# A change to a kernel

A Trainium2 kernel in raw Bass. Each change is traced through the code before it is run; then its result is given, and at the end why.

## The inputs

From the reference program:

~~~python
D_MODEL = 1024
BATCH = 1
SEQ = 256
DEPTH = 4
CHUNK = 64
Q_BLOCK = 128
N_MIXERS = 3
RMS_EPS = 1e-6
NEG_INF = -1e30
SB_HEADS = 16
SB_HEAD_DIM = 64
MLA_HEADS = 16
MLA_NOPE = 64
MLA_ROPE = 32
MLA_V = 64
MLA_Q_RANK = 384
MLA_KV_RANK = 256
ROPE_THETA = 10000.0
SWA_Q_HEADS = 16
SWA_KV_HEADS = 4
SWA_HEAD_DIM = 64
SWA_WINDOW = 128
SWA_WINDOW_CHUNKS = SWA_WINDOW // CHUNK
SWA_KEYS = SWA_WINDOW_CHUNKS * CHUNK
REL_BUCKETS = 32
REL_MAX_DIST = 128
FFN_HIDDEN = -(-8 * D_MODEL // (3 * 256)) * 256
N_SB = (DEPTH + 2) // 3
N_MLA = (DEPTH + 1) // 3
N_SWA = DEPTH // 3
kernel_name = 'interleaved_stickbreak_mla_swa_sink_trunk'
_drawn_inputs = setup_inputs
def setup_inputs(seed: int = 0) -> dict:
    key = jax.random.key(seed)
    ks = iter(jax.random.split(key, 32))
    def w(shape, fan_in):
        return jax.random.normal(next(ks), shape, jnp.float32) * fan_in ** -0.5
    def gain(shape):
        return 1.0 + 0.02 * jax.random.normal(next(ks), shape, jnp.float32)
    def small(shape, s=0.02):
        return s * jax.random.normal(next(ks), shape, jnp.float32)
    D = D_MODEL
    swa_qkv_w = (SWA_Q_HEADS + 2 * SWA_KV_HEADS) * SWA_HEAD_DIM
    return {
        'x': jax.random.normal(next(ks), (BATCH, SEQ, D), jnp.float32),
        'attn_norm': gain((DEPTH, D)),
        'ffn_norm': gain((DEPTH, D)),
        'final_norm': gain((D,)),
        'rel_bias': small((REL_BUCKETS, SWA_Q_HEADS), 0.5),
        'sb_w_qkv': w((N_SB, D, 3 * SB_HEADS * SB_HEAD_DIM), D),
        'sb_w_o': w((N_SB, SB_HEADS * SB_HEAD_DIM, D), SB_HEADS * SB_HEAD_DIM),
        'mla_w_down': w((N_MLA, D, MLA_Q_RANK + MLA_KV_RANK + MLA_ROPE), D),
        'mla_q_norm': gain((N_MLA, MLA_Q_RANK)),
        'mla_kv_norm': gain((N_MLA, MLA_KV_RANK)),
        'mla_w_uq': w((N_MLA, MLA_Q_RANK, MLA_HEADS * (MLA_NOPE + MLA_ROPE)), MLA_Q_RANK),
        'mla_w_ukv': w((N_MLA, MLA_KV_RANK, MLA_HEADS * (MLA_NOPE + MLA_V)), MLA_KV_RANK),
        'mla_w_o': w((N_MLA, MLA_HEADS * MLA_V, D), MLA_HEADS * MLA_V),
        'swa_w_qkv': w((N_SWA, D, swa_qkv_w), D),
        'swa_b_qkv': small((N_SWA, swa_qkv_w)),
        'swa_sinks': small((N_SWA, SWA_Q_HEADS), 0.5),
        'swa_w_o': w((N_SWA, SWA_Q_HEADS * SWA_HEAD_DIM, D), SWA_Q_HEADS * SWA_HEAD_DIM),
        'swa_b_o': small((N_SWA, D)),
        'ffn_w_gate': w((DEPTH, D, FFN_HIDDEN), D),
        'ffn_w_up': w((DEPTH, D, FFN_HIDDEN), D),
        'ffn_w_down': w((DEPTH, FFN_HIDDEN, D), FFN_HIDDEN),
    }
def setup_inputs(seed=0):
    import zlib
    import numpy as np
    out = dict(_drawn_inputs(seed))
    spreads = {}
    factors = {'final_norm': 9.047,
     'mla_q_norm': 8.0,
     'mla_kv_norm': 8.0,
     'swa_b_qkv': 21.956,
     'swa_sinks': 64.0,
     'swa_b_o': 22.312,
     'rel_bias': 6.766}
    for name, (base, spread) in spreads.items():
        noise = np.random.default_rng([zlib.crc32(name.encode()), seed]).standard_normal(out[name].shape)
        drawn = base * np.exp(spread * noise) if base else spread * noise
        out[name] = __import__('jax').numpy.asarray(drawn.astype(out[name].dtype))
    for name, factor in factors.items():
        out[name] = (out[name] * factor).astype(out[name].dtype)
    return out
~~~

## The kernel

This version passes the check below. Parts that the changes do not touch are left out, as marked.

~~~python
import math
from collections import namedtuple
from contextlib import ExitStack
import numpy as np
import concourse.bass as bass
from concourse import mybir
FP32 = mybir.dt.float32
FP32R = mybir.dt.float32r
BF16 = mybir.dt.bfloat16
ALU = mybir.AluOpType
ACT = mybir.ActivationFunctionType
AX_X = mybir.AxisListType.X
P = 128
D = 1024
SEQ = 256
DEPTH = 4
CHUNK = 64
HEADS = 16
HD = 64
KT = D // P
PAIRS = KT // 2
FFN = -(-8 * D // (3 * 256)) * 256
FFN_CHUNKS = FFN // 256
# ... lines 24 to 31 left out
REL_BUCKETS = 32
SB_V_BANKS = ((4, 5), (2, 3))
KV_TILE, ROT_TILE, Q_TILE = 0, 2, 3
MLA_DOWN_BANKS = (4, 5, 3)
# ... lines 36 to 42 stand in the diff
SPLIT_SLOTS = 3
SB_UNITS, MLA_UNITS, SWA_UNITS, FFN_UNITS = 16, 12, 10, 3 * FFN_CHUNKS
MIXER_UNITS = [SB_UNITS, MLA_UNITS, SWA_UNITS, SB_UNITS]
MIXER_BASE = [sum(MIXER_UNITS[:i]) + i * FFN_UNITS for i in range(DEPTH)]
FFN_BASE = [MIXER_BASE[i] + MIXER_UNITS[i] for i in range(DEPTH)]
UNITS = FFN_BASE[-1] + FFN_UNITS
NORMS = 2 * DEPTH + 1
PIECES = [(u, c * UNIT // n, (c + 1) * UNIT // n) for u, n in enumerate((4, 4, 2)) for c in range(n)]
LOOPED = [(FFN_CHUNKS - 3) // 2] * (DEPTH - 1) + [(FFN_CHUNKS - 3) // 2 - 1]
C_IDENT, C_NEGTRI, C_NEGONE, C_ONE, C_KSUM = (i * P for i in range(5))
C_SBMASK = 5 * P
C_MLAMASK = C_SBMASK + 384
C_ALLNEG = C_MLAMASK + 384
C_QROPE = C_ALLNEG + 64
C_KROPE = C_QROPE + 256
C_ONEHOT = C_KROPE + 256
C_WIDTH = C_ONEHOT + 192
# ... lines 60 to 65 left out
def trunk(nc, w, x_in, consts, gains, bv, rel_rows, rel_scratch, out):
    ctx = ExitStack()
    with ctx:
# ... lines 69 to 76 left out
        x_hi = sb("x_hi", [P, KT, SEQ], FP32R)
        x_lo = sb("x_lo", [P, KT, SEQ], FP32R)
        q_all = sb("q_all", [P, HEADS, SEQ])
        k_all = sb("k_all", [P, HEADS, SEQ])
        v_all = sb("v_all", [P, 2, D])
# ... lines 82 to 86 left out
        table = sb("table", [P, C_WIDTH])
        vec = sb("vec", [P, G_WIDTH])
        bv_rows = sb("bv_rows", [P, 256])
        rel_bias = sb("rel_bias", [P, GROUPS, P])
        rel_lut = sb("rel_lut", [16, 192])
        rel_in = sb("rel_in", [REL_BUCKETS, 16])
# ... lines 93 to 97 left out
        RW = 514
        ms = sb("ms", [P, RW])
        guess = sb("guess", [P, RW])
        rstd = sb("rstd", [P, RW])
# ... lines 102 to 105 left out
        bank = [ctx.enter_context(nc.psum_tensor(f"bank{i}", [P, 512], FP32)) for i in range(8)]
# ... lines 107 to 114 left out
        def pair(b):
            return bank[b][:, :].rearrange("p (a s) -> p a s", a=2)
        def buf(i, n):
            return scratch[:, i * n:(i + 1) * n]
        def both(t):
            return t.unsqueeze(1).to_broadcast([P, 2, SEQ])
        def out_pair(j):
            return k_all[:, 2 * j:2 * j + 2, :]
        def squares(j):
            return q_all[:, 2 * j:2 * j + 2, :].rearrange("p a s -> p (a s)")
# ... lines 125 to 130 left out
        hi_done = sem("hi_done")
        lo_done = sem("lo_done")
        unit_used = sem("unit_used")
# ... lines 134 to 141 left out
        table_loaded = sem("table_loaded")
        vec_loaded = sem("vec_loaded")
        bv_loaded = sem("bv_loaded")
        rel_in_loaded = sem("rel_in_loaded")
# ... lines 146 to 150 left out
        squared = sem("squared")
        squares_added = sem("squares_added")
# ... lines 153 to 158 left out
        norm = signals("norm", "x_new hi lo ss sums ms guess rstd")
# ... lines 160 to 169 left out
        def w_tile(slot, t, n=P):
            return w_hi[slot][:, t * n:(t + 1) * n], w_lo[slot][:, t * n:(t + 1) * n]
        block = ctx.enter_context(nc.Block())
        @block.sync
        def _(sp):
            def piece(i):
                u, first, last = PIECES[i]
                sp.dma_start(raw[u][:, first:last], w[u, :, first:last]).then_inc(piece_loaded[i], 16)
            sp.dma_start(x[:, 0:4, :], x_in[:, 0:4, :]).then_inc(x_loaded[0], 16)
            for i in range(4):
                piece(i)
            sp.dma_start(x[:, 4:8, :], x_in[:, 4:8, :]).then_inc(x_loaded[1], 16)
            for i in range(4, 8):
                piece(i)
# ... lines 184 to 192 stand in the diff
                    sp.dma_start(raw[s][:, :], w[turn * RAW_SLOTS + (RAW_SLOTS + s), :, :]).then_inc(raw_loaded[s], 16)
            for j in (0, 1, 3, 2):
                if j == 3:
                    sp.wait_ge(last_ready, 1)
                else:
                    sp.wait_ge(out_ready, j + 1)
                sp.dma_start(out[:, 2 * j:2 * j + 2, :], k_all[:, 2 * j:2 * j + 2, :]).then_inc(out_stored, 16)
            sp.wait_ge(out_stored, 16 * PAIRS)
        @block.gpsimd
        def _(pool):
# ... lines 203 to 207 left out
            def masks():
                pool.wait_ge(one_loaded, 16)
                pool.tensor_copy(ident_b[:, :], ident).then_inc(cast_done, 1)
                pool.wait_ge(table_loaded, 16)
                pool.tensor_copy(mask_b[:, :], table[:, C_SBMASK:C_SBMASK + 832]).then_inc(cast_done, 1)
            def model_squares(n):
                for j in range(PAIRS):
                    if n == 0:
                        pool.wait_ge(x_loaded[j // 2], 16)
                    else:
                        pool.wait_ge(norm.x_new, 4 * n - 4 + j + 1)
# ... lines 219 to 224 left out
                pool.tensor_tensor(ss[:, 0, :], sq_sum[:, 0:SEQ], sq_sum[:, SEQ:2 * SEQ],
                                   ALU.add).then_inc(norm.ss, 1)
            def ffn_products(i):
                f = ffn[i]
                def hidden(c):
                    pool.wait_ge(f.silu, c + 1)
                    pool.wait_ge(f.u_new, c + 1)
                    pool.tensor_tensor(buf(3, 512), buf(2, 512), buf(1, 512), ALU.mult).then_inc(f.hid, 1)
                hidden(0)
                with pool.Fori(1, FFN_CHUNKS) as c:
                    pool.wait_ge(f.lo, c)
                    hidden(c)
            def latent_squares():
# ... lines 238 to 242 left out
                for count, (half, tiles) in enumerate(((1, range(KV_TILE, KV_TILE + KVR_T)),
                                                       (0, range(Q_TILE, Q_TILE + QR_T)))):
                    for k in tiles:
                        pool.wait_ge(c.c_new, k // 2 + 1)
                        dst = sq_sum if k == tiles[0] else sq
# ... lines 248 to 277 left out
            def relative_bias():
# ... lines 279 to 282 left out
                for a in range(2):
                    src = bass.AP(rel_scratch.tensor, a * CHUNK * 192 + CHUNK - 1,
# ... lines 285 to 305 left out
            pool.tensor_tensor(out_pair(3), out_pair(3), both(rstd[:, 0:SEQ]), ALU.mult).then_inc(last_ready, 1)
        @block.scalar
        def _(act):
# ... lines 309 to 313 left out
            def split_ahead(it, u):
                if isinstance(it, int) and u + 6 * it >= UNITS:
                    return
                slot = u % RAW_SLOTS
                act.wait_ge(raw_loaded[slot], it * 32 + 16 * (u // RAW_SLOTS))
                act.wait_ge(unit_used, it * 6 + (u - SPLIT_SLOTS + 1))
                act.activation(w_hi[slot][:, :], raw[slot][:, :], ACT.Copy).then_inc(hi_done, 1)
            def split(u):
                split_ahead(0, u)
            def split_piece(i):
                u, first, last = PIECES[i]
# ... lines 325 to 327 left out
            def norm_hi(n, j):
                if n:
                    act.wait_ge(norm.x_new, 4 * n - 4 + j + 1)
                for k in (2 * j, 2 * j + 1):
                    act.activation(x_hi[:, k, :], x[:, k, :], ACT.Identity, scale=gain(n, k)).then_inc(norm.hi, 1)
            def first_guess(s, count, first, last):
                act.wait_ge(s.ms, count)
                t = step(act.activation(guess[:, first:last], ms[:, first:last], ACT.Ln))
                act.wait_ge(act_step, t)
                act.activation(guess[:, first:last], guess[:, first:last], ACT.Exp, scale=-0.5).then_inc(s.guess, 1)
            def out_projection(i):
                b = FFN_BASE[i] - 4
                for j in range(PAIRS):
                    if j < PAIRS - 1:
                        split(b + j + SPLIT_SLOTS)
                    norm_hi(2 * i + 1, j)
                split(b + PAIRS - 1 + SPLIT_SLOTS)
            def value_half(m, b_used, n, half):
                act.wait_ge(unit_used, b_used)
                act.wait_ge(norm.rstd, n + 1)
                for t in range(2):
                    act.activation(v_all[:, t, 512 * half:512 * half + 512], bank[SB_V_BANKS[half][t]][:, :],
# ... lines 350 to 357 stand in the diff
                value_half(m, b + 4, n, 1)
                split(b + 6)
                split(b + 7)
                def soft(p):
                    e = [buf(h, 384) for h in range(2)]
# ... lines 363 to 372 left out
                def weights(p):
                    for h in range(2):
                        act.wait_ge(m.sums, 2 * p + h + 1)
                        act.activation(buf(4 + h, 384), bank[2 * (p % 2) + h][:, 0:384], ACT.Exp).then_inc(m.att, 1)
# ... lines 377 to 388 left out
            def latent_attention(i):
# ... lines 390 to 407 left out
                act.wait_ge(c.rstd, 1)
                for t in range(2):
                    for half in range(2):
                        if t and half:
                            act.wait_ge(unit_used, b + 5)
                        else:
                            act.wait_ge(m.v_part, 2 * t + half + 1)
                        act.activation(v_all[:, t, 512 * half:512 * half + 512], bank[MLA_V_BANKS[2 * t + half]][:, :],
                                       ACT.Identity, scale=rstd_c[:, 512 + t:513 + t]).then_inc(m.v_new, 1)
# ... lines 417 to 427 left out
                def copy_pt(h):
# ... lines 429 to 431 left out
                    act.activation(buf(4 + h % 2, 384), bank[6 + h % 2][:, 0:384], ACT.Copy).then_inc(m.pt_new, 1)
# ... lines 433 to 442 left out
                    copy_pt(h)
                    exps(h + 2)
                out_hi(KT - 1)
# ... lines 446 to 465 stand in the diff
                    s, sc = small[:, g % 4, :], buf(g % 4, 512)
                    act.wait_ge(m.m_new, g + 1)
                    for c in range(4):
# ... lines 469 to 472 left out
                def copy_pt(g):
# ... lines 474 to 476 left out
                    pt, to = bank[6 + g % 2], buf(4 + g % 2, 512)
                    act.activation(to[0:HD, 0:P], pt[0:HD, 0:P], ACT.Copy).then_inc(m.pt_new, 1)
                    act.activation(to[:, P:512], pt[:, P:512], ACT.Copy).then_inc(m.pt_new, 1)
# ... lines 480 to 487 stand in the diff
                    copy_pt(g)
                    exps(g + 2)
                out_hi(3)
                out_projection(i)
            def swiglu(i):
                f, b, n = ffn[i], FFN_BASE[i], 2 * i + 1
                first_guess(norm, n + 1, 0, 259)
                def silu(c):
                    act.wait_ge(f.g_new, c + 1)
                    act.activation(buf(2, 512), buf(0, 512), ACT.Silu).then_inc(f.silu, 1)
                def hid_hi_part(c, parity):
# ... lines 499 to 511 stand in the diff
                split(b + 3)
                split(b + 4)
                hid_hi_part(0, 0)
                chunk(0, 1)
                chunk(0, 2)
                with act.Fori(0, LOOPED[i]) as it:
# ... lines 518 to 525 stand in the diff
                    else:
                        act.wait_ge(norm.x_new, 4 * n + j + 1)
                        act.activation(squares(j), x[:, 2 * j:2 * j + 2, :].rearrange("p a s -> p (a s)"),
                                       ACT.Square).then_inc(squared, 1)
                if i < DEPTH - 1:
                    split(FFN_BASE[i] + FFN_UNITS - 1 + 3)
            act.dma_start(vec[:, :], gains).then_inc(vec_loaded, 16)
            act.preload_act_table_set("natural_log_exp_and_others")
            act.wait_ge(vec_loaded, 16)
            for j in range(PAIRS):
                if j % 2 == 0:
                    act.wait_ge(x_loaded[j // 2], 16)
                norm_hi(0, j)
                split_piece(2 * j)
# ... lines 540 to 545 stand in the diff
            first_guess(norm, NORMS, 0, SEQ)
        @block.vector
        def _(dve):
            steps = [0]
# ... lines 550 to 553 left out
            def split_ahead(it, u):
                if isinstance(it, int) and u + 6 * it >= UNITS:
                    return
                slot = u % RAW_SLOTS
                dve.wait_ge(hi_done, it * 6 + (u + 1))
                dve.tensor_tensor(w_lo[slot][:, :], raw[slot][:, :], w_hi[slot][:, :].bitcast(FP32),
                                  ALU.subtract).then_inc(lo_done, 1)
            def split(u):
                split_ahead(0, u)
            def split_piece(i):
                u, first, last = PIECES[i]
# ... lines 565 to 568 left out
                dve.tensor_tensor(w_lo[u][:, first:last], raw[u][:, first:last],
                                  w_hi[u][:, first:last].bitcast(FP32),
                                  ALU.subtract).then_inc(lo_done if last == UNIT else piece_lo, 1)
            def norm_lo(n, j):
                for k in (2 * j, 2 * j + 1):
                    dve.wait_ge(norm.hi, 8 * n + k + 1)
                    dve.scalar_tensor_tensor(x_lo[:, k, :], x[:, k, :], gain(n, k), x_hi[:, k, :].bitcast(FP32),
                                             ALU.mult, ALU.subtract).then_inc(norm.lo, 1)
            def refine(s, count, first, last, dst):
# ... lines 578 to 581 left out
                dve.scalar_tensor_tensor(r, r, 1.5, g, ALU.add, ALU.mult).then_inc(s.rstd, 1)
                dve.wait_ge(s.rstd, count)
            def model_rstd(n):
                dve.wait_ge(norm.sums, n + 1)
                width = 259 if n < NORMS - 1 else SEQ
                dve.tensor_scalar(ms[:, 0:width], bank[6][:, 0:width], 1.0 / D, EPS, ALU.mult,
                                  ALU.add).then_inc(norm.ms, 1)
                refine(norm, n + 1, 0, width, rstd)
            R = rstd[:, 0:SEQ]
            def add_to_x(n, j, b):
                xs = x[:, 2 * j:2 * j + 2, :]
                dve.tensor_tensor(xs, pair(b), xs, ALU.add).then_inc(norm.x_new, 1)
            def out_projection(i):
                u, n = FFN_BASE[i] - 4, 2 * i + 1
                def add(j):
                    dve.wait_ge(unit_used, u + j + 1)
                    b = 4 + j % 2
                    if i == 2:
                        t = 2 * j
                        step(dve.scalar_tensor_tensor(x[:, t, :], bank[b][:, 0:SEQ], vec[:, G_BO + t:G_BO + t + 1],
                                                      x[:, t, :], ALU.add, ALU.add))
                        dve.scalar_tensor_tensor(x[:, t + 1, :], bank[b][:, SEQ:512], vec[:, G_BO + t + 1:G_BO + t + 2],
                                                 x[:, t + 1, :], ALU.add, ALU.add).then_inc(norm.x_new, 1)
                    else:
                        add_to_x(n, j, b)
                add(0)
                add(1)
                split(u + SPLIT_SLOTS)
                norm_lo(n, 0)
                split(u + SPLIT_SLOTS + 1)
                norm_lo(n, 1)
                add(2)
                split(u + SPLIT_SLOTS + 2)
                norm_lo(n, 2)
                add(3)
                norm_lo(n, 3)
                split(u + SPLIT_SLOTS + 3)
            def out_lo(m, dst, src, hi):
# ... lines 620 to 627 stand in the diff
                    dve.wait_ge(unit_used, b + 5 + p)
                    src = bank[4 + p % 2]
                    dve.scalar_tensor_tensor(q_all[:, p, :], src[:, 0:SEQ], SB_SCALE, R, ALU.mult,
                                             ALU.mult).then_inc(m.qk_new, 1)
                    dve.tensor_tensor(k_all[:, p, :], src[:, SEQ:512], R, ALU.mult).then_inc(m.qk_new, 1)
# ... lines 633 to 637 left out
                for p in range(KT):
                    for h in range(2):
                        dve.wait_ge(m.ln, 2 * p + h + 1)
                        dve.scalar_tensor_tensor(buf(2 + h, 384), bank[2 * (p % 2) + h][:, 0:384], 0.0, buf(h, 384),
                                                 ALU.max, ALU.add).then_inc(m.softplus, 1)
# ... lines 643 to 648 left out
                dve.wait_ge(m.o_hi, KT)
                out_lo(m, o_lo[:, KT - 1, :], bank[6 + (KT - 1) % 2][:, 0:SEQ], o_hi[:, KT - 1, :])
                out_projection(i)
            def latent_attention(i):
                m, b, n, c = mixer[i], MIXER_BASE[i], 2 * i, latent
                def latent_lo(k, count):
                    dve.wait_ge(c.hi, count)
                    dve.scalar_tensor_tensor(lat_lo[:, k, :], lat[:, k, :], vec[:, G_CQ + k:G_CQ + k + 1],
                                             lat_hi[:, k, :].bitcast(FP32), ALU.mult, ALU.subtract).then_inc(c.lo, 1)
                split(b + 3)
                model_rstd(n)
                dve.wait_ge(unit_used, b + 2)
                dve.tensor_tensor(lat[:, 0:2, :], pair(4), both(R), ALU.mult).then_inc(c.c_new, 1)
                dve.tensor_tensor(lat[:, Q_TILE, :], bank[5][:, SEQ:512], R, ALU.mult).then_inc(c.c_new, 1)
                dve.wait_ge(m.rope_tab, 1)
                dve.tensor_tensor(lat[:, ROT_TILE, :], bank[5][:, 0:SEQ], rope_k[:, :], ALU.mult).then_inc(m.rot_in, 1)
# ... lines 665 to 668 left out
                dve.tensor_scalar(ms[:, SEQ:514], bank[7][:, 0:258], 1.0 / KV_RANK, EPS, ALU.mult,
                                  ALU.add).then_inc(c.ms, 1)
                dve.wait_ge(unit_used, b + 3)
# ... lines 672 to 676 left out
                def keys(r):
# ... lines 678 to 681 left out
                    for half in range(2):
                        src = pair(4 + r)[HD * half:HD * half + HD, :, :]
# ... lines 684 to 698 left out
                dve.tensor_scalar(ms[:, 0:SEQ], bank[1][:, 0:SEQ], 1.0 / Q_RANK, EPS, ALU.mult,
                                  ALU.add).then_inc(c.ms, 1)
# ... lines 701 to 708 left out
                def maxima(h):
# ... lines 710 to 718 left out
                    dve.tensor_scalar(s[:, 2:4], s[:, 0:2], -MLA_SCALE, None, ALU.mult).then_inc(m.max_new, 1)
# ... lines 720 to 723 left out
                def lo(p):
# ... lines 725 to 734 left out
                for h in range(HEADS):
                    inverse(h)
                    maxima(h + 2)
                    if h % 2 == 0 and h >= 2:
                        lo(h // 2 - 1)
                lo(KT - 1)
# ... lines 741 to 766 stand in the diff
                    s, sc = small[:, g % 4, :], buf(g % 4, 512).rearrange("p (c s) -> p c s", c=4)
                    dve.wait_ge(m.logits, g + 1)
                    if g == 0:
# ... lines 770 to 773 left out
                    dve.scalar_tensor_tensor(sc, bank[4 + g % 2][:, :].rearrange("p (c s) -> p c s", c=4),
                                             SWA_SCALE, bias, ALU.mult, ALU.add).then_inc(m.s_new, 1)
# ... lines 776 to 778 left out
                    dve.tensor_scalar(s[:, 4:8], s[:, 0:4], vec[:, G_SINK + g:G_SINK + g + 1], -1.0, ALU.max,
                                      ALU.mult).then_inc(m.m_new, 1)
                def inverse(g):
                    s = small[:, g % 4, :]
                    dve.wait_ge(m.exp_new, 4 * g + 4)
                    dve.wait_ge(m.sink_new, g + 1)
                    step(dve.tensor_tensor(s[:, 8:12], s[:, 8:12], s[:, 0:4], ALU.add))
                    dve.reciprocal(s[:, 12:16], s[:, 8:12]).then_inc(m.r_new, 1)
# ... lines 787 to 794 stand in the diff
                    if g % 2 == 0 and g >= 2:
                        lo(g // 2 - 1)
                lo(3)
                out_projection(i)
            def swiglu(i):
                f, b, n = ffn[i], FFN_BASE[i], 2 * i + 1
                model_rstd(n)
                def tok(v):
                    return v.rearrange("p (a s) -> p a s", a=2)
                def gate(c, used, first=False):
                    dve.wait_ge(unit_used, used)
                    if not first:
                        dve.wait_ge(f.silu, c)
                    dve.tensor_tensor(tok(buf(0, 512)), pair(4), both(R), ALU.mult).then_inc(f.g_new, 1)
                def up(c, used, first=False):
                    dve.wait_ge(unit_used, used)
                    if not first:
                        dve.wait_ge(f.hid, c)
                    dve.tensor_tensor(tok(buf(1, 512)), pair(5), both(R), ALU.mult).then_inc(f.u_new, 1)
                def hid_lo_part(c, parity):
                    dve.wait_ge(f.hi, c + 1)
# ... lines 816 to 829 stand in the diff
                split(b + 4)
                hid_lo_part(0, 0)
                chunk(0, 1)
                chunk(0, 2)
                with dve.Fori(0, LOOPED[i]) as it:
# ... lines 835 to 854 stand in the diff
                    dve.wait_ge(x_loaded[j // 2], 16)
                norm_lo(0, j)
                split_piece(2 * j)
# ... lines 858 to 860 left out
            for i in range(DEPTH):
                (stick_breaking, latent_attention, window_attention)[i % 3](i)
                swiglu(i)
            n = 2 * DEPTH
            model_rstd(n)
            dve.wait_ge(scaled, KT)
            for j in range(PAIRS - 1):
                dve.tensor_tensor(out_pair(j), out_pair(j), both(R), ALU.mult).then_inc(out_ready, 1)
        @block.tensor
        def _(pe):
            def product(dst, wt, xt, first, last, weights_move=False):
                (wh, wl), (xh, xl) = wt, xt
                for n, (a, v) in enumerate(((wh, xh), (wh, xl), (wl, xh))):
                    if weights_move:
                        a, v = v, a
                    ins = pe.matmul(dst, a, v, start=first and n == 0, stop=last and n == 2, skip_group_check=True)
                return ins
            def x_tile(k):
                return x_hi[:, k, :], x_lo[:, k, :]
            def part(u, b, xt, tiles, new=None, count=None):
# ... lines 881 to 886 left out
                if tiles[-1] == KT - 1:
                    last.then_inc(unit_used, 1)
            def two_tiles(u, b, xt, new=None, before=0):
                pe.wait_ge(lo_done, u + 1)
                part(u, b, xt, range(KT), new, lambda k: before + k + 1)
            def model_sums(n):
                if n == 0:
                    pe.wait_ge(one_loaded, 16)
                if n == NORMS - 1:
                    for j in (0, 2, 3):
                        if j == 0:
                            pe.wait_ge(squares_added, 1)
                        else:
                            pe.wait_ge(squared, j + 1)
                        for a in range(2):
                            last = pe.matmul(bank[6][:, 0:SEQ], ones, squares(j)[:, a * SEQ:(a + 1) * SEQ],
                                             start=j + a == 0, stop=j + a == PAIRS)
                    last.then_inc(norm.sums, 1)
                    return
                pe.wait_ge(norm.ss, n + 1)
                pe.matmul(bank[6][:, 0:SEQ], ones, ss[:, 0, :], start=True, stop=True)
                for t, first in enumerate((0, P, CHUNK)):
                    last = pe.matmul(bank[6][:, SEQ + t:SEQ + t + 1], ss[:, 0, first:first + P], ones[:, 0:1],
                                     start=True, stop=True)
                last.then_inc(norm.sums, 1)
# ... lines 912 to 931 left out
            def stick_breaking(i):
                m, b, n = mixer[i], MIXER_BASE[i], 2 * i
                for half in range(2):
                    for kq in range(2):
# ... lines 936 to 938 left out
                        for k in range(4):
# ... lines 940 to 947 left out
                            for t in range(2):
                                xt = tuple(v[:, kk, t * P:(t + 1) * P] for v in (x_hi, x_lo))
# ... lines 950 to 1008 left out
            def latent_attention(i):
# ... lines 1010 to 1040 left out
                for t in range(2):
                    for half in range(2):
                        if t and half:
                            pe.wait_ge(c.ms, 2)
                        for k in range(KVR_T):
                            xt = tuple(v[:, KV_TILE + k, t * P:(t + 1) * P] for v in (lat_hi, lat_lo))
# ... lines 1047 to 1104 left out
                for r in range(4, KT):
                    queries(r)
                pe.wait_ge(m.q_new, KT)
# ... lines 1108 to 1114 left out
                values(HEADS - 1)
                out_part(i, 1, range(0, 7))
                out_part(i, 0, range(7, 8))
                out_part(i, 1, range(7, 8))
# ... lines 1119 to 1130 stand in the diff
                    if g >= GROUPS:
# ... lines 1132 to 1137 stand in the diff
                    for c in range(4):
                        lo = max(c - 1, 0) * CHUNK
                        hi = (c + 1) * CHUNK
                        last = pe.matmul(z[:, (c + 1) * P - (hi - lo):(c + 1) * P],
                                         window_q(g // 2)[r, c, :, :].rearrange("p a s -> p (a s)"),
                                         k_all[r, kt, lo:hi], start=True, stop=True)
                    last.then_inc(m.logits, 1)
                def transposes(g):
# ... lines 1146 to 1151 stand in the diff
                        last = pe.transpose(pt[:, c * P:(c + 1) * P], pr[:, c * P:(c + 1) * P], ident)
                    last.then_inc(m.pt, 1)
                def values(g):
                    if g < 0:
# ... lines 1156 to 1158 left out
                    at, cols = buf(4 + g % 2, 512), slice(HD * (2 * kt + g % 2), HD * (2 * kt + g % 2) + HD)
                    shifted = slice(256 + cols.start, 256 + cols.stop)
                    dst = pair(g // 2)
                    windows = (v_all[0:CHUNK, 0, cols], v_all[:, 0, cols], v_all[:, 0, shifted], v_all[:, 1, cols])
                    for c, v in enumerate(windows):
                        rows = slice(0, CHUNK if c == 0 else P)
# ... lines 1165 to 1181 stand in the diff
                    values(g - 1)
                    transposes(g)
                    if g == GROUPS - 2:
                        out_part(i, 0, range(0, 4))
# ... lines 1186 to 1191 left out
            def swiglu(i):
                f, b, n = ffn[i], FFN_BASE[i], 2 * i + 1
                def tiles(u, b_):
# ... lines 1195 to 1198 left out
                    last.then_inc(unit_used, 1)
                def down(u, parity, first=False, last_chunk=False):
# ... lines 1201 to 1207 left out
                    last.then_inc(unit_used, 1)
                def chunk(it, c0, first=False):
                    c, g = it * 2 + c0, b + 3 * c0 - 1
                    pe.wait_ge(lo_done, it * 6 + (g + 1))
                    pe.wait_ge(f.g_new, c)
                    tiles(g, 4)
                    pe.wait_ge(lo_done, it * 6 + (g + 2))
                    pe.wait_ge(f.u_new, c)
                    tiles(g + 1, 5)
                    pe.wait_ge(lo_done, it * 6 + (g + 3))
                    pe.wait_ge(f.lo, c)
                    down(g + 2, (c0 - 1) % 2, first)
                pe.wait_ge(norm.x_new, 4 * n - 4 + PAIRS - 1)
                two_tiles(b, 4, x_tile, norm.lo, 8 * n)
                model_sums(n)
                two_tiles(b + 1, 5, x_tile)
                chunk(0, 1, first=True)
                chunk(0, 2)
                with pe.Fori(0, LOOPED[i]) as it:
                    chunk(it, 3)
                    chunk(it, 4)
                for c0 in range(3 + 2 * LOOPED[i], FFN_CHUNKS):
                    chunk(0, c0)
                u = b + FFN_UNITS - 1
                pe.wait_ge(lo_done, u + 1)
                pe.wait_ge(f.lo, FFN_CHUNKS)
                down(u, (FFN_CHUNKS - 1) % 2, last_chunk=True)
            for i in range(DEPTH):
                (stick_breaking, latent_attention, window_attention)[i % 3](i)
                swiglu(i)
            model_sums(2 * DEPTH)
# ... lines 1239 to 1253 left out
        for to in (HD + r, HD + ROPE + r):
# ... lines 1255 to 1271 left out
def tiled(w):
    k, m = w.shape
    return w.reshape(k // P, P, m // P, P).transpose(1, 2, 0, 3)
def units(a):
    return a.reshape(P, -1, UNIT).transpose(1, 0, 2)
def moving(w, cols):
    k, m = w.shape
    return w.reshape(k // P, P, m // cols, cols).transpose(1, 2, 0, 3)
def window_heads():
    return [(2 * kp + half) * 4 + g for kp in range(2) for g in range(4) for half in range(2)]
def stream(a):
    w = np.empty((UNITS, P, UNIT), np.float32)
    perm = np.concatenate([np.arange(h * HD, (h + 1) * HD) for h in window_heads()])
    swap = (np.arange(ROPE) + ROPE // 2) % ROPE
    for i in range(DEPTH):
        j, b = i // 3, MIXER_BASE[i]
        if i % 3 == 0:
            qkv = a["sb_w_qkv"][j]
# ... lines 1290 to 1292 left out
            w[b + 12:b + 16] = units(tiled(a["sb_w_o"][j]))
        elif i % 3 == 1:
            down = a["mla_w_down"][j]
            rope = down[:, Q_RANK + KV_RANK:]
            down = np.concatenate([down[:, Q_RANK:Q_RANK + KV_RANK], rope, rope[:, swap],
                                   np.zeros((D, HD), np.float32), down[:, 0:Q_RANK]], axis=1)
            w[b:b + 3] = units(tiled(down))
            uq = a["mla_w_uq"][j].reshape(Q_RANK, HEADS, HD + ROPE)
            uq = np.concatenate([uq, uq[:, :, HD + swap]], axis=2).reshape(Q_RANK, HEADS * P)
            w[b + 5:b + 8] = units(tiled(uq))
            ukv = a["mla_w_ukv"][j].reshape(KV_RANK, HEADS, 2 * HD)
            w[b + 3] = units(tiled(ukv[:, :, 0:HD].reshape(KV_RANK, D)))[0]
            w[b + 4] = units(moving(ukv[:, :, HD:].reshape(KV_RANK, D), D))[0]
            w[b + 8:b + 12] = units(tiled(a["mla_w_o"][j]))
# ... lines 1307 to 1314 stand in the diff
        down = a["ffn_w_down"][i].reshape(FFN_CHUNKS, 2, P, KT, P).transpose(0, 2, 3, 1, 4).reshape(FFN_CHUNKS, P, UNIT)
        gates = [b] + [b + 3 * c - 1 for c in range(1, FFN_CHUNKS)]
        for c, g in enumerate(gates):
            w[g], w[g + 1] = gate[c], up[c]
            w[b + 3 * c + 4 if c < FFN_CHUNKS - 1 else b + FFN_UNITS - 1] = down[c]
# ... lines 1320 to 1322 left out
def kernel(**inputs):
# ... lines 1324 to 1326 left out
    perm = np.concatenate([np.arange(h * HD, (h + 1) * HD) for h in window_heads()])
# ... lines 1328 to 1356 left out
~~~

## The check

Each version is built for the chip and then run in the instruction-level simulator with its race detector on. The run must end, and the outputs must be finite and agree with the reference within bounds. A version can fail by a data race, a semaphore race, a deadlock, NaN or inf, wrong values, a read of memory that it has not written, or a refusal by the build. The simulator fills memory that was never written with NaN and refuses most reads of bytes that still belong to an earlier tile.

## Change 1, to the kernel above

~~~diff
--- before.py
+++ after.py
@@ -36,7 +36,8 @@
 MLA_V_BANKS = (0, 2, 3, 1)
 MLA_Q_BANKS = (0, 2, 3, 1, 0, 1, 6, 7)
 MLA_BANKS = (4, 5, 2, 3)
-SWA_BANKS = (4, 5, 3, 4, 5)
+SWA_BANKS = (4, 5, 3, 6, 7)
+SWA_UNIT = (0, 1, 3, 4, 5)
 GROUPS = 8
 UNIT = 16 * P
 RAW_SLOTS = 3
@@ -184,9 +185,6 @@
             sp.dma_start(table[:, 0:C_KSUM], consts[:, 0:C_KSUM]).then_inc(one_loaded, 16)
             for i in range(8, 10):
                 piece(i)
-            sp.dma_start(rel_in[:, :], rel_rows).then_inc(rel_in_loaded, 16)
-            sp.dma_start(table[:, C_KSUM:C_WIDTH], consts[:, C_KSUM:C_WIDTH]).then_inc(table_loaded, 16)
-            sp.dma_start(bv_rows[:, :], bv).then_inc(bv_loaded, 16)
             with sp.Fori(0, UNITS // RAW_SLOTS - 1) as turn:
                 for s in range(RAW_SLOTS):
                     sp.wait_ge(lo_done, turn * RAW_SLOTS + (s + 1))
@@ -350,8 +348,12 @@
                                    ACT.Identity, scale=rstd[:, SEQ + t:SEQ + t + 1]).then_inc(m.v_new, 1)
             def stick_breaking(i):
                 m, b, n = mixer[i], MIXER_BASE[i], 2 * i
-                split(b + 3)
-                first_guess(norm, n + 1, 0, 259)
+                if i == 0:
+                    first_guess(norm, n + 1, 0, 259)
+                    split(b + 3)
+                else:
+                    split(b + 3)
+                    first_guess(norm, n + 1, 0, 259)
                 value_half(m, b + 2, n, 0)
                 split(b + 4)
                 split(b + 5)
@@ -446,20 +448,14 @@
                 out_projection(i)
             def window_attention(i):
                 m, b, n = mixer[i], MIXER_BASE[i], 2 * i
-                for t in range(5):
-                    if t == 0:
-                        split(b + 3)
-                        first_guess(norm, n + 1, 0, 259)
+                def biased(t):
                     for a in range(2):
                         act.wait_ge(m.q_tmp, t + 1)
                         tile = (8 + a) if t == 0 else 2 * (t - 1) + a
                         dst = k_all[:, a, :].rearrange("p (c s) -> p c s", c=4) if t == 0 else window_q(t - 1)[:, :, a, :]
-                        src = buf(t % 2, 512)[:, a * SEQ:(a + 1) * SEQ].rearrange("p (c s) -> p c s", c=4)
+                        src = buf(4 + t % 2, 512)[:, a * SEQ:(a + 1) * SEQ].rearrange("p (c s) -> p c s", c=4)
                         act.activation(dst, src, ACT.Identity,
                                        bias=vec[:, G_BQK + tile:G_BQK + tile + 1]).then_inc(m.q_new, 1)
-                    if t > 0:
-                        split(b + 3 + t)
-                split(b + 8)
                 def exps(g):
                     if g >= GROUPS:
                         return
@@ -480,8 +476,20 @@
                 def out_hi(r):
                     act.wait_ge(m.av, 2 * r + 2)
                     act.activation(o_hi[:, 2 * r:2 * r + 2, :], pair(r), ACT.Copy).then_inc(m.o_hi, 1)
+                split(b + 3)
+                first_guess(norm, n + 1, 0, 259)
+                biased(0)
+                biased(1)
+                split(b + 4)
+                split(b + 5)
+                biased(2)
                 exps(0)
                 exps(1)
+                split(b + 6)
+                biased(3)
+                split(b + 7)
+                biased(4)
+                split(b + 8)
                 for g in range(GROUPS):
                     if g % 2 == 0 and g >= 2:
                         out_hi(g // 2 - 1)
@@ -499,13 +507,15 @@
                     act.wait_ge(f.hid, c + 1)
                     act.activation(hid_hi[parity][:, :, :].rearrange("p a s -> p (a s)"), buf(3, 512),
                                    ACT.Copy).then_inc(f.hi, 1)
-                def chunk(it, c0):
+                def chunk(it, c0, last_chunk=False):
                     c, g = it * 2 + c0, b + 3 * c0 - 1
                     act.wait_ge(f.lo, c)
                     silu(c)
                     split_ahead(it, g + 3)
                     split_ahead(it, g + 4)
                     hid_hi_part(c, c0 % 2)
+                    if last_chunk:
+                        act.preload_act_table_set("natural_log_exp_and_others")
                     split_ahead(it, g + 5)
                 act.preload_act_table(ACT.Silu)
                 silu(0)
@@ -518,8 +528,7 @@
                     chunk(it, 3)
                     chunk(it, 4)
                 for c0 in range(3 + 2 * LOOPED[i], FFN_CHUNKS):
-                    chunk(0, c0)
-                act.preload_act_table_set("natural_log_exp_and_others")
+                    chunk(0, c0, c0 == FFN_CHUNKS - 1)
                 for j in range(PAIRS):
                     if i < DEPTH - 1:
                         norm_hi(n + 1, j)
@@ -540,6 +549,9 @@
                 split_piece(2 * j + 1)
             split_piece(8)
             split_piece(9)
+            act.dma_start(table[:, C_KSUM:C_WIDTH], consts[:, C_KSUM:C_WIDTH]).then_inc(table_loaded, 16)
+            act.dma_start(rel_in[:, :], rel_rows).then_inc(rel_in_loaded, 16)
+            act.dma_start(bv_rows[:, :], bv).then_inc(bv_loaded, 16)
             for i in range(DEPTH):
                 (stick_breaking, latent_attention, window_attention)[i % 3](i)
                 swiglu(i)
@@ -620,8 +632,12 @@
                 dve.tensor_tensor(dst, src, hi.bitcast(FP32), ALU.subtract).then_inc(m.o_lo, 1)
             def stick_breaking(i):
                 m, b, n = mixer[i], MIXER_BASE[i], 2 * i
-                split(b + 3)
-                model_rstd(n)
+                if i == 0:
+                    model_rstd(n)
+                    split(b + 3)
+                else:
+                    split(b + 3)
+                    model_rstd(n)
                 for u in range(b + 4, b + 7):
                     split(u)
                 def qk(p):
@@ -741,26 +757,22 @@
                 out_projection(i)
             def window_attention(i):
                 m, b, n = mixer[i], MIXER_BASE[i], 2 * i
-                split(b + 3)
-                model_rstd(n)
-                for t in range(5):
-                    dve.wait_ge(unit_used, b + t + 1)
+                def over_rms(t):
+                    dve.wait_ge(unit_used, b + SWA_UNIT[t] + 1)
                     if t >= 2:
                         dve.wait_ge(m.q_new, 2 * t - 2)
-                    dve.tensor_tensor(buf(t % 2, 512).rearrange("p (a s) -> p a s", a=2), pair(SWA_BANKS[t]), both(R),
-                                      ALU.mult).then_inc(m.q_tmp, 1)
-                    if t > 0:
-                        split(b + 3 + t)
-                dve.wait_ge(bv_loaded, 16)
-                for t in range(3):
-                    if t < 2:
-                        dve.wait_ge(m.v_part, t + 1)
-                    else:
-                        dve.wait_ge(unit_used, b + 6)
-                    dst = v_all[:, t, 0:256] if t < 2 else v_all[:, 0, 256:512]
-                    dve.scalar_tensor_tensor(dst, bank[t][:, 0:256], rstd[:, SEQ + t:SEQ + t + 1], bv_rows[:, :],
-                                             ALU.mult, ALU.add).then_inc(m.v_new, 1)
-                split(b + 8)
+                    dve.tensor_tensor(buf(4 + t % 2, 512).rearrange("p (a s) -> p a s", a=2), pair(SWA_BANKS[t]),
+                                      both(R), ALU.mult).then_inc(m.q_tmp, 1)
+                def windows():
+                    dve.wait_ge(bv_loaded, 16)
+                    for t in range(3):
+                        if t < 2:
+                            dve.wait_ge(m.v_part, t + 1)
+                        else:
+                            dve.wait_ge(unit_used, b + 3)
+                        dst = v_all[:, t, 0:256] if t < 2 else v_all[:, 0, 256:512]
+                        dve.scalar_tensor_tensor(dst, bank[t][:, 0:256], rstd[:, SEQ + t:SEQ + t + 1], bv_rows[:, :],
+                                                 ALU.mult, ALU.add).then_inc(m.v_new, 1)
                 def scores(g):
                     if g >= GROUPS:
                         return
@@ -787,8 +799,21 @@
                 def lo(r):
                     dve.wait_ge(m.o_hi, r + 1)
                     out_lo(m, o_lo[:, 2 * r:2 * r + 2, :], pair(r), o_hi[:, 2 * r:2 * r + 2, :])
+                split(b + 3)
+                model_rstd(n)
+                over_rms(0)
+                over_rms(1)
+                split(b + 4)
+                windows()
+                split(b + 5)
+                over_rms(2)
                 scores(0)
                 scores(1)
+                split(b + 6)
+                over_rms(3)
+                split(b + 7)
+                over_rms(4)
+                split(b + 8)
                 for g in range(GROUPS):
                     inverse(g)
                     scores(g + 2)
@@ -816,14 +841,15 @@
                     dve.tensor_tensor(hid_lo[parity][:, :, :].rearrange("p a s -> p (a s)"), buf(3, 512),
                                       hid_hi[parity][:, :, :].rearrange("p a s -> p (a s)").bitcast(FP32),
                                       ALU.subtract).then_inc(f.lo, 1)
-                def chunk(it, c0):
+                def chunk(it, c0, last_chunk=False):
                     c, g = it * 2 + c0, b + 3 * c0 - 1
                     gate(c, it * 6 + (g + 1))
                     split_ahead(it, g + 3)
                     up(c, it * 6 + (g + 2))
                     split_ahead(it, g + 4)
                     hid_lo_part(c, c0 % 2)
-                    split_ahead(it, g + 5)
+                    if not last_chunk:
+                        split_ahead(it, g + 5)
                 gate(0, b + 1, first=True)
                 split(b + 3)
                 up(0, b + 2, first=True)
@@ -835,20 +861,29 @@
                     chunk(it, 3)
                     chunk(it, 4)
                 for c0 in range(3 + 2 * LOOPED[i], FFN_CHUNKS):
-                    chunk(0, c0)
-                for j in range(PAIRS):
+                    chunk(0, c0, c0 == FFN_CHUNKS - 1)
+                def add(j):
                     if j < PAIRS - 1:
                         dve.wait_ge(f.acc, j + 1)
                     else:
                         dve.wait_ge(unit_used, b + FFN_UNITS)
                     add_to_x(n + 1, j, j)
-                    if i < DEPTH - 1:
-                        norm_lo(n + 1, j)
-                    elif j == 2:
-                        dve.wait_ge(squared, 2)
-                        dve.tensor_tensor(squares(0), squares(0), squares(1), ALU.add).then_inc(squares_added, 1)
+                add(0)
+                add(1)
                 if i < DEPTH - 1:
+                    norm_lo(n + 1, 0)
+                    add(2)
+                    norm_lo(n + 1, 1)
+                    add(3)
+                    norm_lo(n + 1, 2)
+                    norm_lo(n + 1, 3)
+                    split(b + FFN_UNITS + 1)
                     split(b + FFN_UNITS + 2)
+                else:
+                    add(2)
+                    dve.wait_ge(squared, 2)
+                    dve.tensor_tensor(squares(0), squares(0), squares(1), ALU.add).then_inc(squares_added, 1)
+                    add(3)
             dve.wait_ge(vec_loaded, 16)
             for j in range(PAIRS):
                 if j % 2 == 0:
@@ -1119,12 +1154,18 @@
                 out_rest(i)
             def window_attention(i):
                 m, b, n = mixer[i], MIXER_BASE[i], 2 * i
-                for t in range(5):
-                    if t >= 3:
-                        pe.wait_ge(m.q_tmp, t - 2)
-                    two_tiles(b + t, SWA_BANKS[t], x_tile, norm.lo if t == 0 else None, 8 * n)
-                    if t == 1:
-                        model_sums(n)
+                two_tiles(b, SWA_BANKS[0], x_tile, norm.lo, 8 * n)
+                two_tiles(b + 1, SWA_BANKS[1], x_tile)
+                model_sums(n)
+                u = b + 2
+                pe.wait_ge(lo_done, u + 1)
+                for t, first in enumerate((0, P, CHUNK)):
+                    for k in range(KT):
+                        xt = tuple(v[:, k, first:first + P] for v in (x_hi, x_lo))
+                        last = product(bank[t][:, 0:256], w_tile(u % 3, k, 256), xt, k == 0, k == KT - 1,
+                                       weights_move=True)
+                    last.then_inc(m.v_part if t < 2 else unit_used, 1)
+                two_tiles(b + 3, SWA_BANKS[2], x_tile)
                 def place(g):
                     return g // 4, slice(HD * (g % 2), HD * (g % 2) + HD)
                 def logits(g):
@@ -1132,6 +1173,8 @@
                         return
                     kt, r = place(g)
                     z = bank[4 + g % 2]
+                    if g % 2 == 0:
+                        pe.wait_ge(m.q_new, 4 + g)
                     if g >= 2:
                         pe.wait_ge(m.s_new, g - 1)
                     pe.matmul(z[:, 0:CHUNK], ident_b[:, :], all_neg, start=True, stop=True)
@@ -1146,6 +1189,8 @@
                     pe.wait_ge(m.p_new, g + 1)
                     if g >= 2:
                         pe.wait_ge(m.pt_new, 2 * g - 2)
+                    else:
+                        pe.wait_ge(m.q_tmp, 4 + g)
                     pr, pt = buf(g % 4, 512), bank[6 + g % 2]
                     pe.transpose(pt[0:CHUNK, 0:P], pr[:, CHUNK:P], ident)
                     for c in range(1, 4):
@@ -1165,17 +1210,11 @@
                         last = pe.matmul(dst[r, :, c * CHUNK:(c + 1) * CHUNK], v, at[rows, c * P:(c + 1) * P],
                                          start=True, stop=True)
                     last.then_inc(m.av, 1)
-                pe.wait_ge(m.q_new, 10)
                 logits(0)
                 logits(1)
-                u = b + 5
-                pe.wait_ge(lo_done, u + 1)
-                for t, first in enumerate((0, P, CHUNK)):
-                    for k in range(KT):
-                        xt = tuple(v[:, k, first:first + P] for v in (x_hi, x_lo))
-                        last = product(bank[t][:, 0:256], w_tile(u % 3, k, 256), xt, k == 0, k == KT - 1,
-                                       weights_move=True)
-                    last.then_inc(m.v_part if t < 2 else unit_used, 1)
+                pe.wait_ge(norm.ms, n + 1)
+                two_tiles(b + 4, SWA_BANKS[3], x_tile)
+                two_tiles(b + 5, SWA_BANKS[4], x_tile)
                 pe.wait_ge(m.v_new, 3)
                 for g in range(GROUPS):
                     logits(g + 2)
@@ -1307,8 +1346,8 @@
         else:
             qkv = a["swa_w_qkv"][j]
             w[b] = units(tiled(qkv[:, D:D + 256]))[0]
-            w[b + 1:b + 5] = units(tiled(qkv[:, perm]))
-            w[b + 5] = units(moving(qkv[:, D + 256:], 256))[0]
+            w[[b + 1, b + 3, b + 4, b + 5]] = units(tiled(qkv[:, perm]))
+            w[b + 2] = units(moving(qkv[:, D + 256:], 256))[0]
             w[b + 6:b + 10] = units(tiled(a["swa_w_o"][j][perm]))
         b = FFN_BASE[i]
         gate, up = (units(tiled(a[n][i])) for n in ("ffn_w_gate", "ffn_w_up"))
~~~

### Trace

1. The diff, hunk by hunk.
- Constants: `SWA_BANKS` becomes (4, 5, 3, 6, 7), and `SWA_UNIT` is new.
- SP loses three loads (`rel_in`, the upper `table`, `bv_rows`). ACT issues them after `split_piece(9)`, with the same semaphores.
- `stick_breaking` on ACT and DVE: at i == 0 the rstd work precedes `split(b + 3)`.
- `window_attention` on ACT, DVE and PE: reordered, with temporaries in `buf(4 + t % 2, 512)`, values as unit b+2, and new waits on `q_new`, `q_tmp` and `norm.ms`.
- ACT `swiglu`: the table preload moves into `chunk` under `last_chunk`.
- DVE `swiglu`: `split_ahead(it, g + 5)` is skipped under `last_chunk`, and the tail gains `split(b + FFN_UNITS + 1)`. The adds are regrouped.
- Host `stream`: window units are reordered.

2. Host layout. `units(tiled(qkv[:, perm]))` gives 1024 columns, 8 tiles, 4 units, assigned to b+1, b+3, b+4, b+5. The values are `moving(..., 256)`, 8*256 = 2048 = UNIT, at b+2. PE uses b, b+1, b+2 (`w_tile(u % 3, k, 256)`), b+3, b+4, b+5. `SWA_UNIT` +1 gives waits b+1, b+2, b+4, b+5, b+6. These agree.

3. Window banks. Is bank 4 free for `logits(0)`? It waits `q_new` 4, so `biased(0)` and `biased(1)` are complete, hence `over_rms(0)` and `over_rms(1)` have read banks 4 and 5. Bank 6 for b+4: `pe.wait_ge(norm.ms, n + 1)` follows DVE's read of the sums. Transposes into banks 6 and 7 wait `q_tmp` 4 and 5, which are the reads by `over_rms(3)` and `over_rms(4)`. Banks 0 to 3 were read by the FFN adds before `norm_lo(n, 3)`, which unit b awaits through `norm.lo`. `logits(g)` needs `window_q(g // 2)`; `q_new` 4+g gives 4, 6, 8, 10. Closed.

4. Window temporaries. `over_rms(2)` overwrites buf 4 after `q_new` 2, `over_rms(3)` buf 5 after 4, `over_rms(4)` buf 4 after 6. `copy_pt(0)` writes buf 4 after `biased(4)`: it waits `m.pt` 1, which goes back through `p_new` and `r_new` to DVE's `split(b + 8)`, and that waits for ACT's `split(b + 8)`, issued after `biased(4)`. These indices already exist (`buf(4 + g % 2, 512)`), so no space grows. Closed.

5. Could the window order deadlock?
- ACT `split(b+5)` waits unit_used b+3, which PE reaches from lo_done b+3 alone.
- DVE `scores(0)` waits logits 1, which needs `q_new` 4, already given.
- `split(b+6)` needs ACT past `exps(1)`, fed by `scores(1)`.
- `over_rms(3)` needs unit b+4, whose lo is `split(b+4)`.
- `over_rms(4)` needs b+5, whose lo is `split(b+5)`.

No cycle.

6. Moved loads. The same columns go to the same semaphores, each raised once by 16. ACT has no printed wait before them that depends on these loads. Closed on the printed lines.

7. First stick-breaking. Whether `model_sums(0)` on PE comes before unit 3 is in the left-out lines, so this stays undecided and no verdict is drawn from it.

8. FFN tail: which call carries `last_chunk`? FFN = ceil(8192/768)*256 = 11*256, so `FFN_CHUNKS` = 11 and `FFN_UNITS` = 33. `LOOPED` = [(11-3)//2]*3 + [3] = [4, 4, 4, 3]. For i = 0, 1, 2 the Fori covers chunks 3 to 10, and `range(3 + 2 * LOOPED[i], FFN_CHUNKS)` is `range(11, 11)`, which is empty. For i = 3 it is `range(9, 11)`, so `last_chunk` is True only there.

9. Consequence on ACT: for i < 3 no `preload_act_table_set` follows the Silu loop. Values are not shown to change by that alone; the Trainium skill's ScalarE page says a compiler pass normally puts a load before activations that need one. ACT still splits b+34 once, in the loop.

10. Consequence on DVE, layer 0: b = FFN_BASE[0] = 16, next mixer base b' = 49. Loop first trip, it = 0, c0 = 3: g = b+8, g+5 = b+13 = 29. Middle trip, it = 1, c0 = 4: g = b+11, 6+g+5 = b+22 = 38. Last trip, it = 3, c0 = 4: 18+b+11+5 = b+34 = 50. The guard `if not last_chunk:` is open inside the Fori, so unit 50 is split there and `lo_done` reaches 51. Then the tail runs `split(b + FFN_UNITS + 1)`, which is unit 50 again. Its only wait, `hi_done` >= 51, is already met. `lo_done` becomes 52 before unit 51 has been split.

11. Does anything keep the second read of `raw[2]` (50 % 3 = 2) safe? SP waits `lo_done, turn * RAW_SLOTS + (s + 1)`; with turn = 16, s = 2 that is 51. It is met by the loop's split, and SP then issues the load of unit 53 into `raw[2]`. The second split on DVE reads `raw[2]` after the adds and `norm_lo`, with no wait on `raw_loaded`. Nothing orders this DMA write with that read. If the load lands first, w_lo becomes unit 53's raw values minus unit 50's w_hi.

12. Is `w_lo[2]` protected? PE's `part` for unit 50 needs lo_done 51, already met by the loop's split. After unit 49, released by the last `norm_lo`, PE may read `w_lo[2]` while DVE rewrites it. Nothing orders these either.

13. The surplus count persists. Unit 51 on PE waits lo_done 52, met by the duplicate, although `split(b + FFN_UNITS + 2)` has not yet written `w_lo[0]` for it. SP likewise waits 52 for slot 0 and may overwrite unit 51's raw bytes before DVE has read them. Each of layers 0 to 2 adds one more.

14. Layer 3: `last_chunk` skips g+5 = b+34, beyond UNITS, where `split_ahead` returns anyway. The squares branch keeps its order add 0, 1, 2, squares, add 3. Closed.

15. Could the surplus hang first? Waits on `lo_done` are all >=, and an extra increment only releases them early. The sole incrementer visible is DVE, so the count itself is not disputed between engines; what breaks is memory ordering. Wrong values could follow, but the race detector meets the unordered `raw` and `w_lo` accesses at the end of layer 0.

16. Weighing: the window rewrite closes. The duplicate split of unit 50 is certain from the constants, and its read of `raw[2]` is unordered with SP's load of unit 53. The forecast is a data race on the weight slots after the first FFN, with wrong values as the next possibility.

Verdict before the run: it fails with a data race (chance of passing: 4 in 100).

### Result

The version failed with a data race.

~~~text
RaceCondition: Single-core race (core 0)
READ(raw2) without proper synchronization with prior op WRITE(raw2) that updates raw_loaded2 to 272, but this READ only waited on raw_loaded2 >= 256. The prior op is SDMA packets on HWDGE queue of SP (qSPDynamicHW) engines 0,1,2,3,4,5,6,7,8,9,10,11,12,13,14,15 (#63 on engine 0).
Prior Instruction I-99 :  SP DMACopy out=[dt.float32@raw2_set:[[2048, 128], [1, 2048]], R64[SP_bcreg0_lo:SP_bcreg0_hi]] in=[dt.float32@w_set:R[SP_tmp_97][[2048, 128], [1, 2048]], R64[SP_bcreg0_lo:SP_bcreg0_hi]] queue=qSPDynamicHW mode=Copy oob_is_err=True cce_op=AluOpType.bypass single_packet=False ant_dge_precooked=True  update:S[raw_loaded2]+=16
Current Instruction I-2073 : DVE TensorTensor wait:S[hi_done]>=51 out=[dt.float32r@w_lo2_set:[[2048, 128], [1, 2048]]] in=[dt.float32@raw2_set:[[2048, 128], [1, 2048]], dt.float32@w_hi2_set:[[2048, 128], [1, 2048]]] op=AluOpType.subtract  update:S[lo_done]++1
~~~

## Trying a fix

Steps 8, 10 and 11 hold. I-2073 with `hi_done` >= 51 is the tail's second split of unit 50, whose data is `raw_loaded2` 256; I-99, raising it to 272, loads unit 53. `LOOPED` must leave chunk 10 outside the Fori so that `last_chunk` reaches it.

~~~diff
--- before.py
+++ after.py
@@ -50,5 +50,5 @@
 NORMS = 2 * DEPTH + 1
 PIECES = [(u, c * UNIT // n, (c + 1) * UNIT // n) for u, n in enumerate((4, 4, 2)) for c in range(n)]
-LOOPED = [(FFN_CHUNKS - 3) // 2] * (DEPTH - 1) + [(FFN_CHUNKS - 3) // 2 - 1]
+LOOPED = [(FFN_CHUNKS - 3) // 2 - 1] * DEPTH
 C_IDENT, C_NEGTRI, C_NEGONE, C_ONE, C_KSUM = (i * P for i in range(5))
 C_SBMASK = 5 * P
~~~

Every layer now loops over chunks 3 to 8 and unrolls 9 and 10 on ACT, DVE and PE. DVE skips b+34 in chunk 10 and splits it once in the tail, so `lo_done` again counts units and SP's load of unit 53 waits for that read. The ACT preload also appears in layers 0 to 2. No cycle shows, since ACT's split of b+35 needs only `unit_used` b+33. The remaining risk is the rewritten window layer, which the failing run never reached. Chance of passing: 88 in 100.

The patched version passed the check.

By the patched code no unit is split twice, and in the simulator's run no read of `raw[2]` was left unordered; a chip was not tried. It cures the fault, keeps the deferred split and the ACT preload, and gives up only one looped trip, now unrolled, in layers 0 to 2. "needs only `unit_used` b+33" is false: `split_ahead` also waits on `raw_loaded`, behind `norm_hi`. The tail's split of b+34 exists only in layers 0 to 2.

## Why change 1 failed

The rule is in the code: `lo_done` tells the SP that a raw slot is free, so a unit may be split only once. Before the change, the loop made the split of b+34 and the tail's only split was `split(b + FFN_UNITS + 2)`. A chip would be exposed too: by the code, the DMA may overwrite `raw[2]` before or during the read, giving a wrong `w_lo`.

The trace in hindsight. Step 10 decided it, and step 11 named the access pair.

One false wording: step 5 says PE reaches `unit_used` b+3 "from lo_done b+3 alone". PE's queue first needs `norm.lo` for unit b and `norm.ss` in `model_sums`. Both are produced upstream, so no cycle follows.

Step 7 stays open on left-out lines, though the patched version's pass shows no deadlock there. The rewrite of `w_lo[2]` in step 12 and the surplus counts in step 13 were not run past the first error; they come from the same duplicate split, and the patched version has neither. Its pass supports the closings of steps 3 to 6 under the simulator.

To carry over. When work moves from a loop body to a tail under a "last" flag, list which iterations are unrolled for each layer and whether the flag is ever True there; then count that each unit is split exactly once, since a second split overruns the semaphore that frees its slot.
